# A change to a kernel

A Trainium2 kernel in raw Bass. Each change is traced through the code before it is run; then its result is given, and at the end why.

## The inputs

From the reference program:

~~~python
D_MODEL = 1024
BATCH = 1
SEQ = 512
DEPTH = 1
DEC_BATCH = 1
DEC_SEQ = 1024
PAST_LEN = 128
ATT_HEADS = 4
ATT_QK_DIM = 64
ATT_V_DIM = 2 * ATT_QK_DIM
ATT_WIDTH = ATT_HEADS * ATT_V_DIM
Q_BLOCK = 128
HG_HEADS = 4
HG_K = 128
HG_V = 128
HG_WIDTH = HG_HEADS * HG_V
HG_CHUNK = 64
MIX_WIDTH = ATT_WIDTH + HG_WIDTH
IN_SPLITS = (ATT_HEADS * 2 * ATT_QK_DIM, ATT_HEADS * 2 * ATT_QK_DIM, ATT_WIDTH,
             HG_HEADS * HG_K, HG_HEADS * HG_K, HG_HEADS * HG_K, HG_WIDTH, HG_WIDTH)
IN_WIDTH = sum(IN_SPLITS)
N_EXPERTS = 16
EC_CAPACITY = 2
EXPERT_FF = 1024
EPS = 1e-6
kernel_name = 'hybrid_diffattn_hgrn2_ec_encoder'
_drawn_inputs = setup_inputs
def setup_inputs(seed: int = 0) -> dict:
    key = jax.random.key(seed)
    ks = jax.random.split(key, 20)
    nrm = jax.random.normal
    f32 = jnp.float32
    return {
        'x_prompt': nrm(ks[0], (BATCH, SEQ, D_MODEL), f32),
        'x_sample': nrm(ks[1], (DEC_BATCH, DEC_SEQ, D_MODEL), f32),
        'norm_mix_g': 1.0 + 0.02 * nrm(ks[2], (DEPTH, D_MODEL), f32),
        'w_in': nrm(ks[3], (DEPTH, D_MODEL, IN_WIDTH), f32) * D_MODEL ** -0.5,
        'lambda_q1': 0.1 * nrm(ks[4], (DEPTH, ATT_QK_DIM), f32),
        'lambda_k1': 0.1 * nrm(ks[5], (DEPTH, ATT_QK_DIM), f32),
        'lambda_q2': 0.1 * nrm(ks[6], (DEPTH, ATT_QK_DIM), f32),
        'lambda_k2': 0.1 * nrm(ks[7], (DEPTH, ATT_QK_DIM), f32),
        'diff_subln_g': 1.0 + 0.02 * nrm(ks[8], (DEPTH, ATT_V_DIM), f32),
        'hgrn_lb': 0.5 * nrm(ks[9], (DEPTH, 2, HG_HEADS * HG_K), f32),
        'hgrn_norm_g': 1.0 + 0.02 * nrm(ks[10], (DEPTH, HG_V), f32),
        'w_out': nrm(ks[11], (DEPTH, MIX_WIDTH, D_MODEL), f32) * MIX_WIDTH ** -0.5,
        'norm_ffn_g': 1.0 + 0.02 * nrm(ks[12], (DEPTH, D_MODEL), f32),
        'w_router': nrm(ks[13], (DEPTH, D_MODEL, N_EXPERTS), f32) * D_MODEL ** -0.5,
        'w_gate': nrm(ks[14], (DEPTH, N_EXPERTS, D_MODEL, EXPERT_FF), f32) * D_MODEL ** -0.5,
        'w_up': nrm(ks[15], (DEPTH, N_EXPERTS, D_MODEL, EXPERT_FF), f32) * D_MODEL ** -0.5,
        'w_down': nrm(ks[16], (DEPTH, N_EXPERTS, EXPERT_FF, D_MODEL), f32) * EXPERT_FF ** -0.5,
        'final_norm_g': 1.0 + 0.02 * nrm(ks[17], (D_MODEL,), f32),
    }
def setup_inputs(seed=0):
    import zlib
    import numpy as np
    out = dict(_drawn_inputs(seed))
    spreads = {}
    factors = {'lambda_k1': 3.092,
     'lambda_q2': 3.058,
     'diff_subln_g': 4.29,
     'hgrn_norm_g': 4.728,
     'norm_ffn_g': 4.133,
     'final_norm_g': 2.872}
    for name, (base, spread) in spreads.items():
        noise = np.random.default_rng([zlib.crc32(name.encode()), seed]).standard_normal(out[name].shape)
        drawn = base * np.exp(spread * noise) if base else spread * noise
        out[name] = __import__('jax').numpy.asarray(drawn.astype(out[name].dtype))
    for name, factor in factors.items():
        out[name] = (out[name] * factor).astype(out[name].dtype)
    return out
~~~

## The kernel

This version passes the check below. Parts that the changes do not touch are left out, as marked.

~~~python
import itertools
from contextlib import ExitStack, contextmanager
from dataclasses import dataclass
import numpy as np
import concourse.bass as bass
from concourse import mybir
F32 = mybir.dt.float32
F32R = mybir.dt.float32r
I32 = mybir.dt.int32
U32 = mybir.dt.uint32
ALU = mybir.AluOpType
ACT = mybir.ActivationFunctionType
AX_X = mybir.AxisListType.X
P = 128
D = 1024
DT = D // P
# ... lines 17 to 20 left out
T_SAMPLE, T_PROMPT = 1024, 512
N_TOK = T_SAMPLE + T_PROMPT
COL_AQ, COL_AK, COL_AV, COL_HQ, COL_HFF, COL_HFB, COL_HI, COL_HG = range(0, 8 * BLK, BLK)
HALF = DT // 2
CUTS = 2
EXPERTS = 16
FF = 1024
FT = FF // P
CAP_SAMPLE, CAP_PROMPT = 2 * T_SAMPLE // EXPERTS, 2 * T_PROMPT // EXPERTS
# ... lines 30 to 33 left out
GROUPS = [0, 32, 64]
# ... lines 35 to 38 left out
def level_masks():
# ... lines 40 to 43 left out
    for k in range(1, 6):
        half = 1 << (k - 1)
# ... lines 46 to 55 left out
        self.sem, self.end = sem, 0
class Signal:
    def __init__(self, line, per, ahead=True, times=HEADS):
        self.sem, self.per = line.sem, per
# ... lines 60 to 62 left out
    def at(self, i, k):
        return i * self.per + (self.start + k + 1)
# ... lines 65 to 90 left out
def keep_clock(pe, bank, ident, count):
    for _ in range(count):
        pe.matmul(bank[:, 0:P], ident[:], ident[:], start=True, stop=True)
class Rounds:
    def __init__(self, sem, table, table_last, shares, index):
        self.sem, self.shares, self.index = sem, shares, index
        rows = lambda first, end: slice(GROUPS[first], GROUPS[end] + EXPERTS)
# ... lines 98 to 106 left out
    def step(self, dve, n):
        rows, table, column, what = self.steps[n]
# ... lines 109 to 121 left out
def build(nc, x_s, x_p, g_mix, w_in, lq1, lk1, lq2, lk2, subln, lb_cols, hg_norm, w_out, g_ffn,
          w_router, w_gate, w_up, w_down, g_final, masks_in, dist_in, ident_in, out_p, out_s):
    h2_dram = nc.dram_tensor("h2_rows", (N_TOK, D), F32, kind="Internal").ap()
    y_dram = nc.dram_tensor("y_rows", (N_TOK, D), F32, kind="Internal").ap()
    turned_dram = nc.dram_tensor("turned_rows", (D, T_PROMPT), F32, kind="Internal").ap()
    with ExitStack() as whole:
        keep = lambda name, shape, dt=F32: whole.enter_context(nc.sbuf_tensor(name, shape, dt))
        psum = whole.enter_context(nc.psum_tensor("psum", [P, 8 * BLK], F32))
        banks = [psum[:, b * BLK:(b + 1) * BLK] for b in range(8)]
        ident = keep("ident", [P, P])
        aff, aff_last = keep("aff", [CHOICE_ROWS, T_SAMPLE // 2]), keep("aff_last", [CHOICE_ROWS, HALF_P])
        shares, index = keep("shares", [CHOICE_ROWS, P]), keep("index", [CHOICE_ROWS, P], U32)
        index_cols, gate_cols = keep("index_cols", [P, 3, EXPERTS], I32), keep("gate_cols", [P, 2, EXPERTS])
# ... lines 135 to 140 left out
class Constants:
    def __init__(self, nc, ctx, sem, ident, minus_half, aff, shares, ins):
        keep = lambda name, shape: ctx.enter_context(nc.sbuf_tensor(name, shape, F32))
        self.ins, self.ident, self.minus_half, self.aff, self.shares = ins, ident, minus_half, aff, shares
# ... lines 145 to 156 left out
    def load_ident(self, sp):
        sp.dma_start(self.ident[:], self.ins["ident"]).then_inc(self.ident_in, 16)
# ... lines 159 to 222 left out
def mixer_memory(nc, ctx):
    sb = lambda name, shape, dt=F32: ctx.enter_context(nc.sbuf_tensor(name, shape, dt))
# ... lines 225 to 277 left out
        m.gate, m.at = of[f"gate{end}"], of[f"at{end}"]
# ... lines 279 to 286 left out
    p.turned = [tile.rearrange("p (n c) -> p n c", c=P) for tile in spare[6:8]]
# ... lines 288 to 291 left out
def normalise(sem, g, T, x, g_mix, consts, tiles, mem, before=None, turned_dram=None):
# ... lines 293 to 298 left out
    turned, hi_done, lo_done = (signal(name, 2 * NT) for name in ("turned", "hi_done", "lo_done"))
# ... lines 300 to 307 left out
    def tensor(pe):
        def body(step):
            kind, t = step
            if kind == "turn":
                if g == 0 and t == 0:
                    pe.wait_ge(consts.ident_in, 16)
                pe.wait_ge(scaled.sem, scaled.at(0, t))
                for b in range(2):
                    if t >= len(tiles):
                        read = hi_done if before else lo_done
                        pe.wait_ge(read.sem, read.at(0, 2 * (t - len(tiles)) + b))
                    elif before:
                        pe.wait_ge(before.signals["lo_done"].sem, before.signals["lo_done"].last(0))
                    for n in range(4):
                        mm = pe.transpose(bank(t, b)[:, n * P:(n + 1) * P],
                                          mem.h[t % H][:, (4 * b + n) * P:(4 * b + n + 1) * P], consts.ident[:])
                    mm.then_inc(turned.sem, 1)
        return body
    def scalar(act):
        def body(step):
            kind, t = step
            if kind == "square":
                act.wait_ge(x_in[t].sem, x_in[t].last(0))
                if t:
                    act.wait_ge(squared.sem, squared.at(0, t - 1))
                act.activation(mem.junk[:], mem.xt[t][:], ACT.Square, accum_out=ss[:, t:t + 1]).then_inc(squared.sem, 1)
            elif kind == "split" and before:
                if t >= 2:
                    act.wait_ge(stored[t % 2], 16 * (t // 2))
                for b in range(2):
                    act.wait_ge(turned.sem, turned.at(0, 2 * t + b))
                    act.copy(mem.turned[t % 2][:, 4 * b:4 * b + 4, :], chunked(bank(t, b))).then_inc(hi_done.sem, 1)
                act.wait_ge(hi_done.sem, hi_done.at(0, 2 * t + 1))
                act.dma_start(turned_dram.rearrange("(n p) c -> p n c", p=P)[:, :, t * P:(t + 1) * P],
                              mem.turned[t % 2]).then_inc(stored[t % 2], 16)
            elif kind == "split":
                for b in range(2):
                    act.wait_ge(turned.sem, turned.at(0, 2 * t + b))
                    act.copy(mem.hT_hi[:, 4 * b:4 * b + 4, t * P:(t + 1) * P], chunked(bank(t, b))).then_inc(hi_done.sem, 1)
        return body
    def vector(dve):
        def body(step):
            kind, t = step
            if kind == "square":
                dve.wait_ge(squared.sem, squared.at(0, t))
                dve.tensor_scalar(ms[:, t:t + 1], ss[:, t:t + 1], 1.0 / D, EPS, ALU.mult, ALU.add).then_inc(summed.sem, 1)
            elif kind == "scale":
                if t == 0:
                    dve.wait_ge(g_in.sem, g_in.last(0))
                dve.wait_ge(powed.sem, powed.at(0, t))
                if t >= H:
                    dve.wait_ge(turned.sem, turned.at(0, 2 * (t - H) + 1))
                dve.scalar_tensor_tensor(mem.h[t % H][:], mem.xt[t][:], rstd[:, t:t + 1], mem.g_row[:],
                                         ALU.mult, ALU.mult).then_inc(scaled.sem, 1)
            elif kind == "split" and not before:
                for b in range(2):
                    dve.wait_ge(hi_done.sem, hi_done.at(0, 2 * t + b))
                    part = (slice(None), slice(4 * b, 4 * b + 4), slice(t * P, (t + 1) * P))
                    dve.tensor_tensor(mem.hT_lo[part], chunked(bank(t, b)), mem.hT_hi[part].bitcast(F32),
                                      ALU.subtract).then_inc(lo_done.sem, 1)
        return body
    def gpsimd(pool):
        def body(step):
            kind, t = step
            if kind == "square":
                pool.wait_ge(summed.sem, summed.at(0, t))
                pool.tensor_tensor(rstd[:, t:t + 1], ms[:, t:t + 1], consts.minus_half[:, 0:1], ALU.pow).then_inc(powed.sem, 1)
        return body
    return Heads(None, (), (load, load_g), tensor, scalar, vector, gpsimd, {"lo_done": lo_done, "g_in": g_in, "stored": stored})
def unpack(sem, turned_dram, mem, before):
# ... lines 378 to 381 left out
    half_of = lambda part, q: of(mem.hT_halves[part][2 * q // HALF], q % (HALF // 2))
# ... lines 383 to 387 left out
    def scalar(act):
        def body(step):
            q = step[1]
            act.wait_ge(loaded[q], 16)
            if 2 * q >= HALF:
                act.wait_ge(summed.sem, summed.last(HEADS - 1))
            act.copy(half_of(0, q), of(mem.hT_raw, q)).then_inc(hi_done.sem, 1)
        return body
    def vector(dve):
        def body(step):
            q = step[1]
            dve.wait_ge(hi_done.sem, hi_done.at(0, q))
            dve.tensor_tensor(half_of(1, q), of(mem.hT_raw, q), half_of(0, q).bitcast(F32),
                              ALU.subtract).then_inc(lo_done.sem, 1)
# ... lines 402 to 405 left out
class Projection:
    def __init__(self, sem, T, cols, ring, by_dve, banks, w_in, mem, before=None, rows=None):
        self.by_block = before is None
        self.cols, self.ring, self.mem, self.banks, self.before, self.rows = cols, ring, mem, banks, before, rows
# ... lines 410 to 458 left out
    def multiply(self, pe, j, u, b, part, first):
        tile, half = divmod(u, 2)
# ... lines 461 to 464 left out
        if self.rows and first and not self.by_block and (u, b, part) == (1, 0, 0):
            pe.wait_ge(self.rows.sem, self.rows.last(0))
        if half == 0 and part == 0:
# ... lines 468 to 470 left out
            if self.rows and first and u == 0:
                if self.by_block and b == 0:
                    pe.wait_ge(self.rows.sem, self.rows.at(0, 2 * BC - 1))
                elif self.by_block:
                    pe.wait_ge(self.rows.sem, self.rows.last(0))
                elif b == 0:
                    pe.wait_ge(self.rows.sem, self.rows.at(0, HALF // 2 - 1))
# ... lines 478 to 538 left out
def mix(nc, ctx, x_s, x_p, g_mix, w_in, lq1, lk1, lq2, lk2, subln, lb_cols, hg_norm, w_out, g_ffn, w_router,
        masks_in, dist_in, ident_in, ident, minus_half, psum, banks, aff, aff_last, shares, index, index_cols, gate_cols, h2_dram, y_dram, turned_dram):
    sem = ctx.enter_context(semaphores(nc, "m"))
    consts = Constants(nc, ctx, sem, ident, minus_half, aff, shares,
# ... lines 543 to 553 left out
    o = project_out(sem, (x_s, x_p), w_out, g_ffn, w_router, consts, banks, mem_o, aff, aff_last, shares, index, index_cols, gate_cols, h2_dram, y_dram, u_p.signals["lo_done"], h_p, a_p)
# ... lines 555 to 564 left out
        at = joined[1].index(("h", step)) + 1
# ... lines 566 to 576 left out
        elif step[1] not in (0, 11):
            crossing += [("h", s) for n in range(CUTS) for s in h_p.proj.piece(CUTS * (step[1] - 1) + n)]
        crossing += at_step.get(step, ())
    at_tile = {("split", 2): [("split", 0)], ("split", 3): [("split", 1)], ("turn", 5): [("unit", 0, 0, 0)],
               ("turn", 6): [("unit", 0, 0, 1)], ("turn", 7): [("unit", 1, 0, 0)], ("split", 7): [("unit", 1, 0, 1)]}
# ... lines 582 to 596 left out
        def heads(body, steps, units, then=None, lone_steps={}, other=tile):
# ... lines 598 to 692 left out
def hgrn(sem, g, T, w_in, masks_in, consts, banks, mem, after, rows):
    plain, sem = sem, lambda name: plain(f"h_{name}")
    NT, NB = T // P, T // BLK
    ident, lb, one_minus_lb, hg_g, carried, minus_half = (
        consts.ident, consts.lb, consts.one_minus_lb, consts.hg_g, consts.carried, consts.minus_half)
    X, FAR, TURN = banks[0:4], banks[4], banks[5]
    V, Q, FF_, FB, G = range(5)
    proj = Projection(sem, T, [COL_HI, COL_HQ, COL_HFF, COL_HFB, COL_HG], 5, [Q, G], banks[6:8], w_in, mem,
# ... lines 701 to 772 left out
        at = BLK - (BLK >> (k - 1))
# ... lines 774 to 888 left out
    def scalar(act):
        start_signals(act, [proj.hi, proj.land_act, q_taken, v_rows, far_placed, k_rows, squared])
        taken = {V: v_turned, Q: q_taken, FF_: gates, FB: gates, G: gate_taken}
        def body(step, i, j):
# ... lines 893 to 905 left out
            elif kind == "start":
# ... lines 907 to 909 left out
                for d in range(2):
                    act.copy(mem.q[d][:, 0:T], mem.land[Q][:, 0:T]).then_inc(q_taken.sem, 1)
# ... lines 912 to 943 left out
    def vector(dve):
# ... lines 945 to 947 left out
        def level(d, b, k, i):
# ... lines 949 to 952 left out
            half = 1 << (k - 1)
# ... lines 954 to 1049 left out
    def gpsimd(pool):
        start_signals(pool, [k_made, gate_taken, placed, powed, *decayed])
        carry = Carrier(pool, carried[1], minus_half)
# ... lines 1053 to 1059 left out
        def body(step, i, j):
            kind = step[0]
            if kind == "start":
                all_mixed(pool)
                pool.wait_ge(o_summed.sem, o_summed.last(i - 1))
                for d in range(2):
                    pool.wait_ge(gates.sem, gates.at(i, d))
                    carry()
                    pool.tensor_scalar(mem.k[d][:, 0:T], mem.f1[d][:, 0:T], -1.0, 1.0, ALU.mult,
                                       ALU.add).then_inc(k_made.sem, 1)
                pool.wait_ge(squared.sem, squared.last(i - 1))
                decays(i, 0)
                pool.wait_ge(proj.land_dve.sem, proj.land_dve.at(i, 2 * NB - 1))
                pool.wait_ge(mixed.sem, mixed.last(i - 1))
                carry()
                pool.tensor_copy(mem.gate[:, 0:T], mem.land[G][:, 0:T]).then_inc(gate_taken.sem, 1)
            elif kind == "level":
                b, k = step[1:]
                if k == 7 and b + 1 < NB:
                    for d in range(2):
                        pool.wait_ge(updated[d].sem, updated[d].at(i, 8 * b + 7))
                    decays(i, b + 1)
            elif kind == "diag":
                b = step[1]
                pool.wait_ge(summed_up.sem, summed_up.at(i, 4 * b + 3))
                pool.wait_ge(gate_taken.sem, gate_taken.at(i, 0))
                for n, z in enumerate(range(0, P, 32)):
                    pool.wait_ge(placed.sem, placed.at(i, 4 * b + n - 1))
                    carry(slice(z, z + 32))
                    pool.tensor_copy(mem.at[z:z + 32, b * BC:(b + 1) * BC, z:z + 32],
                                     mem.masked[z:z + 32, 0, :, :]).then_inc(placed.sem, 1)
            elif kind == "mean":
                b = step[1]
                pool.wait_ge(placed.sem, placed.last(i))
                pool.wait_ge(mean.sem, mean.at(i, b))
                pool.wait_ge(normed.sem, normed.at(i, b - NB))
                cols = slice(BC * b, BC * (b + 1))
                pool.tensor_tensor(rstd[:, cols], ms[:, cols], minus_half[:, 0:BC], ALU.pow).then_inc(powed.sem, 1)
# ... lines 1098 to 1101 left out
def attention(sem, g, T, w_in, dist_in, consts, banks, mem, before):
    plain, sem = sem, lambda name: plain(f"a_{name}")
    NT, NB = T // P, T // BLK
    ident, slope_cols, neg_lam, att_g, carried, minus_half = (
        consts.ident, consts.slope_cols, consts.neg_lam, consts.att_g, consts.carried, consts.minus_half)
    TURN, OUT = banks[4], banks[5]
    Q, K, V = range(3)
# ... lines 1109 to 1174 left out
    first = [("pieces", n) for n in range(last)]
    first[4 * NB:4 * NB] = [("take", 0), ("take", 1)]
    first = beside_at(first, proj)
# ... lines 1178 to 1338 left out
    def vector(dve):
        carry = Carrier(dve, carried[0], minus_half)
        start_signals(dve, [proj.lo, slopes, taken, biased, ratio, weighed, scales, rescaled, normed, mixed])
        def body(step, i, j):
# ... lines 1343 to 1345 left out
            elif kind == "take":
# ... lines 1347 to 1364 left out
                dve.tensor_copy(slope_now, slope_cols[:, 1, bass.ds(j, 1)]).then_inc(slopes.sem, 1)
# ... lines 1366 to 1422 left out
        def body(step, i, j):
            kind = step[0]
            if kind == "mean":
                b = step[1]
                pool.wait_ge(scales.sem, scales.at(i, 4 * b + 3))
                pool.wait_ge(normed.sem, normed.at(i, b - 1))
                pool.tensor_tensor(rstd[:, 0:BC], ms[:, 8:8 + BC], minus_half[:, 0:BC], ALU.pow).then_inc(powed.sem, 1)
# ... lines 1430 to 1433 left out
def project_out(sem, xs, w_out, g_ffn, w_router, consts, banks, mem, aff, aff_last, shares, index, index_cols, gate_cols, h2_dram, y_dram, rows, before_h, before):
    NT = N_TOK // P
    ident, minus_half = consts.ident, consts.minus_half
# ... lines 1437 to 1444 left out
    turned, h_turned, logits = plain("turned"), plain("h_turned"), plain("logits")
# ... lines 1446 to 1454 left out
    def mixed_half(u):
        tile, half = u // 2, 1 - u % 2
        return mem.mixT[tile][:, half * HALF:(half + 1) * HALF, :]
    one, two, three = (slice(first, first + EXPERTS) for first in GROUPS)
# ... lines 1459 to 1465 left out
    def rows_of(t):
        group, at = divmod(t, BC)
        first = GROUPS[group]
# ... lines 1469 to 1492 left out
            tiles.append(("split", 2 * t + 2))
# ... lines 1494 to 1496 left out
            tiles.append(("turn", 0))
# ... lines 1498 to 1502 left out
            tiles.append(("turn", t - 1))
# ... lines 1504 to 1514 left out
            tiles.append(("rows", t))
        if t + 1 < NT:
            tiles.append(("split", 2 * t + 3))
# ... lines 1518 to 1525 left out
    def late_loads(sp):
# ... lines 1527 to 1533 left out
        for t in range(NT + 1):
# ... lines 1535 to 1542 left out
            if t:
# ... lines 1544 to 1547 left out
                sp.dma_start(h2_dram[at:at + P, :], h2[(t - 1) % 2][:]).then_inc(h_out[(t - 1) % 2], 16)
# ... lines 1549 to 1551 left out
    def tensor(pe):
        def body(step):
# ... lines 1554 to 1577 left out
            elif kind == "turn":
                pe.wait_ge(normed, t + 1)
                for b in range(2):
# ... lines 1581 to 1585 left out
                    mm.then_inc(turned, 1)
# ... lines 1587 to 1598 left out
            elif kind == "place":
# ... lines 1600 to 1602 left out
                pe.transpose(TURNED[0:EXPERTS, 0:P], a_row, ident[:]).then_inc(shares_turned, 1)
# ... lines 1604 to 1606 left out
            elif kind == "merge":
# ... lines 1608 to 1613 left out
                rows = (one, three)[t]
# ... lines 1615 to 1618 left out
    def scalar(act):
        def body(step):
# ... lines 1621 to 1632 left out
            elif kind == "weights":
                n = t
                act.wait_ge(w_in[slot[n]], 16 * (slot[:n].count(slot[n]) + 1))
                if n == 0:
                    act.wait_ge(rows.sem, rows.last(0))
# ... lines 1638 to 1642 left out
            elif kind == "turn":
                for b in range(2):
                    act.wait_ge(turned, 2 * t + b + 1)
# ... lines 1646 to 1669 left out
        def body(step):
            kind, t = step[0:2]
            if kind == "mean":
                pool.wait_ge(mean, t + 1)
                pool.tensor_tensor(rstd[:, t:t + 1], ms[:, t:t + 1], minus_half[:, 0:1], ALU.pow).then_inc(powed, 1)
            elif kind == "back":
                pool.wait_ge(chosen.sem, chosen.ends[1])
                pool.tensor_copy(back_index[one, :], index[two, 0:P][:, ::-1]).then_inc(backed, 1)
                pool.tensor_copy(index_f[one, :], index[one, 0:P]).then_inc(backed, 1)
                pool.tensor_copy(index_f[three, low], index[three, FIRST]).then_inc(backed, 1)
            elif kind == "merge" and t == 0:
                at, _, _, _, ((to, _),) = lists[0]
                pool.wait_ge(merged_s, 2)
                pool.tensor_tensor(apart[at], apart[at], later[at], ALU.mult).then_inc(moved_s, 1)
                pool.wait_ge(moved_s, 1)
                pool.tensor_tensor(index_f[to], index_f[at], apart[at], ALU.add).then_inc(moved_s, 1)
            elif kind == "split":
                u = t
                pool.wait_ge(m_hi, u + 1)
                pool.tensor_tensor(mem.w_lo[:, u % 2, :, :], mixed_half(u),
                                  mem.w_hi[:, u % 2, :, :].bitcast(F32), ALU.subtract).then_inc(m_lo, 1)
        return body
    def vector(dve):
        def body(step):
# ... lines 1694 to 1712 left out
            elif kind == "norm":
                dve.wait_ge(powed, t + 1)
                if t >= 2:
                    dve.wait_ge(h_out[t % 2], 16 * (t // 2))
                    dve.wait_ge(turned, 2 * (t - 1))
# ... lines 1718 to 1735 left out
            elif kind == "merge" and t == 0:
                dve.wait_ge(backed, 4)
                at, first, second, before, ((to, _),) = lists[0]
                dve.tensor_tensor(later[at], second, first, ALU.is_gt).then_inc(merged_s, 1)
                dve.scalar_tensor_tensor(apart[at], back_index[at], float(before), index_f[at], ALU.add,
                                         ALU.subtract).then_inc(merged_s, 1)
                dve.tensor_tensor(best[to], first, second, ALU.max).then_inc(merged_s, 1)
            elif kind == "merge" and t == 1:
                dve.wait_ge(chosen.sem, chosen.ends[2])
                dve.tensor_copy(back_index[three, low], index[three, LAST][:, ::-1]).then_inc(merged_p, 1)
                at, first, second, before, results = lists[1]
                dve.tensor_tensor(later[at], second, first, ALU.is_gt).then_inc(merged_p, 1)
# ... lines 1748 to 1750 left out
                for to in results:
                    dve.tensor_tensor(best[to], first, second, ALU.max).then_inc(merged_p, 1)
# ... lines 1753 to 1757 left out
                of = slice(0, EXPERTS)
                dve.wait_ge(columns_turned, 1)
                dve.tensor_copy(index_cols[:, 1, :], SUMS[0][0][:, of]).then_inc(columns, 1)
                dve.tensor_copy(gate_cols[:, 1, :], SUMS[0][1][:, of]).then_inc(columns, 1)
                dve.wait_ge(columns_turned, 2)
                dve.tensor_scalar(index_cols[:, 0, :], SUMS[1][0][:, of], float(T_SAMPLE), None, ALU.add).then_inc(columns, 1)
                dve.tensor_copy(index_cols[:, 2, :], SUMS[1][0][:, of]).then_inc(columns, 1)
                dve.tensor_copy(gate_cols[:, 0, :], SUMS[1][1][:, of]).then_inc(columns, 1)
        return body
    return Heads(None, (early, beside, tiles), (early_loads, late_loads), tensor, scalar, vector, gpsimd, {})
def experts(nc, ctx, w_gate, w_up, w_down, g_final, ident, minus_half, psum, banks, index_cols, gate_cols, h2_dram, y_dram, out_p, out_s):
    RAW, PARTS, PAIRS, UNITS = 8, 4, EXPERTS // 2, 3 * DT
# ... lines 1770 to 1775 stand in the diff
    with ExitStack() as c:
        sem = c.enter_context(semaphores(nc, "e"))
        sb = lambda name, shape, dt=F32: c.enter_context(nc.sbuf_tensor(name, shape, dt))
        raw = sb("raw", [P, RAW, FF])
        w_hi, w_lo = sb("we_hi", [P, PARTS, FF], F32R), sb("we_lo", [P, PARTS, FF], F32R)
        rows_p, rows_s = sb("rows_p", [P, D]), sb("rows_s", [P, D])
# ... lines 1782 to 1784 left out
        hid_both, hid_lo = hid_parts[:, :, 0:2 * CAP_PROMPT], hid_parts[:, :, CAP_PROMPT:CAP_PROMPT + SLOTS]
        hid_hi = {slice(0, CAP_PROMPT): hid_parts[:, :, 0:CAP_PROMPT],
                  slice(CAP_PROMPT, SLOTS): hid_parts[:, :, CAP_PROMPT + SLOTS:]}
        sample_slots = slice(CAP_PROMPT, SLOTS)
        silu, hid = sb("silu", [P, FT, SLOTS]), sb("hid", [P, FT, SLOTS])
        low_rows = sb("low_rows", [CAP_PROMPT, D])
        result_p, result_s = sb("result_p", [CAP_PROMPT, D]), sb("result_s", [P, D])
        carried_act = sb("carried_act", [P, 1])
        carried_pool = sb("carried_pool", [P, 6])
        index_p = sb("index_p", [CAP_PROMPT, 2], I32)
# ... lines 1795 to 1797 left out
        late_s, late_p = sb("late_s", [P, 2, D]), sb("late_p", [CAP_PROMPT, 2, D])
        ss, ms, rstd = (sb(name, [P, NT + 2 * LATE]) for name in ("ss", "ms", "rstd"))
        when = {**{q: u for q, u in enumerate(of_tiles)}, **{NT + 2 * f + part: us[part] for f, us in enumerate(of_late) for part in range(2)}}
        in_turn = sorted(when, key=lambda q: when[q]) + [NT + 2 * LATE - 1, NT + 2 * LATE - 2]
        rank = {q: n + 1 for n, q in enumerate(in_turn)}
# ... lines 1803 to 1813 left out
        turned = Signal(sem("turned"), 2 * 4)
        x_hi_made, x_lo_made = Signal(sem("x_hi_made"), 2 * 4), Signal(sem("x_lo_made"), 2 * 4)
# ... lines 1816 to 1821 left out
        gathered = Signal(sem("gathered"), 32 + 16, ahead=False)
# ... lines 1823 to 1828 left out
        def half(p, stage):
            first = (p + {"gate": 0, "up": 1, "down": 0, "turn": 1}[stage]) % 2
            return banks[4 * first:4 * first + 4]
        def pair_of_banks(p, stage, b):
            first = 4 * ((p + {"gate": 0, "up": 1}[stage]) % 2) + 2 * b
            both = psum[:, first * BLK:(first + 2) * BLK].rearrange("p (n c) -> p n c", c=BLK)
# ... lines 1835 to 1837 left out
        def pair_steps(i, late, last):
            out = []
            after = {Q - 1: ("gate", 0), Q: ("silu", 0), 2 * Q - 1: ("up", 0), 2 * Q: ("high", 0), 2 * Q + 1: ("low", 0),
                     3 * Q - 1: ("gate", 1), 3 * Q: ("silu", 1), 4 * Q - 1: ("up", 1), 4 * Q: ("high", 1), 4 * Q + 1: ("low", 1)}
            for p in range(2):
                for n in range(UNITS):
                    ahead = n + PARTS - 1
                    if ahead < UNITS:
                        out.append(("split", i, p, ahead))
                    elif not (last and p == 1):
                        out.append(("split", *next_of(i, p), ahead - UNITS))
                    out.append(("unit", i, p, n))
                    if n in after:
                        out.append((after[n][0], i, p, after[n][1]))
                    if n == 4 * Q + 2 and not (last and p == 1):
                        out.append(("turn", *next_of(i, p)))
                    if late:
                        u = (2 * i + p - FIRST_LATE) * UNITS + n
                        out += [(kind, i, p, q) for later, kind in enumerate(("square", "mean", "norm")) for q in beside(u, later)]
# ... lines 1857 to 1866 stand in the diff
                    body(*step)
            for i in range(LOOPED, PAIRS):
                for step in pair_steps(i, True, i == PAIRS - 1):
                    body(*step)
        TILE = 2 * CAP_PROMPT + CAP_SAMPLE
        two_tiles = lambda bank: bank[:].rearrange("p (n c) -> p n c", c=TILE)
        def turned_parts(p, parts, tiles):
            if p == 0:
                return [(parts[0][:, tiles, :], slice(CAP_PROMPT, TILE)), (parts[1][:, tiles, 0:CAP_PROMPT], slice(0, CAP_PROMPT))]
            return [(parts[1][:, tiles, CAP_PROMPT:SLOTS], slice(2 * CAP_PROMPT, TILE))]
        with nc.Block() as block:
            @block.sync
            def _(sp):
# ... lines 1880 to 1891 left out
                    to = out_s[t * P:(t + 1) * P, :] if t < T_SAMPLE // P else out_p[t * P - T_SAMPLE:(t + 1) * P - T_SAMPLE, :]
                    sp.wait_ge(normed, rank[t])
                    sp.dma_start(to, y[:, s, :]).then_inc(y_out[s], 16)
                def loads(i, late):
                    for p in range(2):
# ... lines 1897 to 1903 stand in the diff
                                w, h = (w_gate, w_up)[n // Q % 2], n // (2 * Q)
                                at = (n % Q) * 2 * P
                                src = w[0, bass.ds(e, 1), at:at + 2 * P, h * BLK:(h + 1) * BLK].rearrange("e (a p) f -> p (e a) f", p=P)
                                to = raw[:, s, :].rearrange("p (a f) -> p a f", f=BLK)
                            else:
                                at = (n - 4 * Q) * P
                                src, to = w_down[0, bass.ds(e, 1), at:at + P, :].rearrange("e p f -> p e f"), raw[:, s:s + 1, :]
# ... lines 1911 to 1926 left out
            def _(pe):
                start_signals(pe, [used, turned])
                def body(kind, i, p, n=None):
                    if kind == "gather":
                        if p == 0:
                            keep_clock(pe, half(p, "gate")[0], ident, 28)
                    elif kind == "turn":
                        pe.wait_ge(gathered.sem, gathered.at(i, 16 * p + 31))
                        pe.wait_ge(product.sem, product.at(i, 4 * p - 1))
                        for b, bank in enumerate(half((p - 1) % 2, "turn")):
                            for k in range(2):
                                at = (2 * b + k) * P
                                if p == 0:
# ... lines 1940 to 1953 stand in the diff
                                pe.wait_ge(gate_sum.sem, gate_sum.at(i, 4 * p + 1))
                            elif n == 3 * Q:
                                pe.wait_ge(up_sum.sem, up_sum.at(i, 4 * p + 1))
                            for a in range(2):
                                k = 2 * (n % Q) + a
# ... lines 1959 to 1964 stand in the diff
                                                   stop=(k == DT - 1), skip_group_check=True)
                        else:
                            k = n - 4 * Q
                            if k % 2 == 0:
                                pe.wait_ge(hid_lo_made.sem, hid_lo_made.at(i, 4 * p + k // 2))
                            if k == 0:
                                pe.wait_ge(gate_sum.sem, gate_sum.at(i, 4 * p + 3))
                            out = half(p, "down")
                            a, b = hid_hi[sample_slots][:, k, :], hid_lo[:, k, sample_slots]
                            both = hid_both[:, k, :]
                            for h in range(2):
                                u, v = (w[:, s, h * BLK:(h + 1) * BLK] for w in (w_hi, w_lo))
                                first, last = k == 0, k == FT - 1
                                pe.matmul(out[2 + h][:], a, u, start=first, stop=False)
                                pe.matmul(out[2 + h][:], a, v, start=False, stop=False)
                                pe.matmul(out[2 + h][:], b, u, start=False, stop=last)
                                pe.matmul(out[h][:], both, u, start=first, stop=False)
# ... lines 1982 to 1985 left out
            def _(act):
                start_signals(act, [hi, x_hi_made, gate_first, up_first, silued, hid_hi_made, scaled_low, scaled_s])
                def body(kind, i, p, n=None):
                    if kind == "split":
                        s = n % RAW
                        act.wait_ge(raw_in[s].sem, raw_in[s].at(i, 16 * (p * (UNITS // RAW) + n // RAW) + 15))
                        act.wait_ge(used.sem, used.at(i, p * UNITS + n - PARTS))
                        act.copy(w_hi[:, n % PARTS, :], raw[:, s, :]).then_inc(hi.sem, 1)
                    elif kind == "turn":
                        act.wait_ge(used.sem, used.at(i, p * UNITS - FT - 1))
                        for b, bank in enumerate(half((p - 1) % 2, "turn")):
                            act.wait_ge(turned.sem, turned.at(i, 4 * p + b))
# ... lines 1998 to 2000 left out
                    elif kind == "gate":
                        act.wait_ge(used.sem, used.at(i, p * UNITS + (2 * n + 1) * Q - 1))
# ... lines 2003 to 2006 left out
                    elif kind == "up":
                        act.wait_ge(used.sem, used.at(i, p * UNITS + (2 * n + 2) * Q - 1))
                        for b in range(2):
                            e = 4 * p + 2 * n + b
                            act.wait_ge(hid_lo_made.sem, hid_lo_made.at(i, e - 4))
                            act.copy(hid[:, 2 * (e % 4):2 * (e % 4) + 2, :], pair_of_banks(p, "up", b)[0]).then_inc(up_first.sem, 1)
# ... lines 2013 to 2025 left out
                    elif kind == "result":
# ... lines 2027 to 2029 left out
                        for h in range(2):
                            act.activation(low_rows[:, h * BLK:(h + 1) * BLK], half(p, "down")[h][CAP_PROMPT:P, :], ACT.Copy,
                                           scale=gate_cols[CAP_PROMPT:P, 0, bass.ds(2 * i + p, 1)]).then_inc(scaled_low.sem, 1)
                        for h in range(2):
                            act.activation(result_s[:, h * BLK:(h + 1) * BLK], half(p, "down")[2 + h][:], ACT.Copy,
                                           scale=gate_cols[:, 1, bass.ds(2 * i + p, 1)]).then_inc(scaled_s.sem, 1)
                    elif kind == "square":
# ... lines 2037 to 2046 left out
                        rows = rows_at(q)
                        act.activation(junk[0:rows.shape[0], :], rows, ACT.Square, accum_out=column(ss, q)).then_inc(squared, 1)
                    elif kind == "last":
                        act.wait_ge(used.sem, used.at(i, p * UNITS + UNITS - 1))
                        act.wait_ge(scaled_p.sem, scaled_p.at(i, 2 * p - 1))
                        for h in range(2):
                            act.activation(low_rows[:, h * BLK:(h + 1) * BLK], half(p, "down")[h][CAP_PROMPT:P, :], ACT.Copy,
                                           scale=gate_cols[CAP_PROMPT:P, 0, EXPERTS - 1:EXPERTS]).then_inc(scaled_low.sem, 1)
# ... lines 2055 to 2058 left out
            def _(dve):
                start_signals(dve, [lo, x_lo_made, gate_sum, up_sum, product, hid_lo_made, scaled_p])
                def body(kind, i, p, n=None):
# ... lines 2062 to 2065 left out
                    elif kind == "turn":
                        for b, bank in enumerate(half((p - 1) % 2, "turn")):
# ... lines 2068 to 2071 left out
                            made.then_inc(x_lo_made.sem, 1)
                    elif kind == "gate":
                        for b in range(2):
                            e = 4 * p + 2 * n + b
                            part = silu[:, 2 * (e % 4):2 * (e % 4) + 2, :]
                            second = pair_of_banks(p, "gate", b)[1]
                            dve.wait_ge(gate_first.sem, gate_first.at(i, e))
                            dve.tensor_tensor(part, part, second, ALU.add).then_inc(gate_sum.sem, 1)
                    elif kind == "up":
                        for b in range(2):
                            e = 4 * p + 2 * n + b
                            part = hid[:, 2 * (e % 4):2 * (e % 4) + 2, :]
                            second = pair_of_banks(p, "up", b)[1]
                            dve.wait_ge(up_first.sem, up_first.at(i, e))
                            dve.tensor_tensor(part, part, second, ALU.add).then_inc(up_sum.sem, 1)
# ... lines 2087 to 2108 left out
                    elif kind == "norm":
                        rows = rows_at(n)
# ... lines 2111 to 2113 left out
                        dve.scalar_tensor_tensor(rows, rows, column(rstd, n), g_row[0:rows.shape[0], :],
                                                 ALU.mult, ALU.mult).then_inc(normed, 1)
                    elif kind == "last":
                        of_p, of_s = in_turn[-2:]
                        f, e = LATE - 1, slice(EXPERTS - 1, EXPERTS)
                        dve.wait_ge(used.sem, used.at(i, p * UNITS + UNITS - 1))
                        dve.wait_ge(late_in[f % 2][1], 16 * (f // 2 + 1))
                        for h in range(2):
                            part = rows_at(of_p)[:, h * BLK:(h + 1) * BLK]
                            dve.scalar_tensor_tensor(part, half(p, "down")[h][0:CAP_PROMPT, :], gate_cols[0:CAP_PROMPT, 0, e], part,
# ... lines 2124 to 2130 left out
                        for h in range(2):
                            part = rows_at(of_s)[:, h * BLK:(h + 1) * BLK]
                            dve.scalar_tensor_tensor(part, half(p, "down")[2 + h][:], gate_cols[:, 1, e], part,
# ... lines 2134 to 2136 left out
                            body("norm", i, p, q)
                run(dve, body)
            @block.gpsimd
            def _(pool):
                start_signals(pool, [indexed, written])
# ... lines 2142 to 2162 stand in the diff
                        pool.wait_ge(scaled_p.sem, scaled_p.at(i, 2 * p + 1))
                        pool.wait_ge(scaled_s.sem, scaled_s.at(i, 2 * p + 1))
                        carry()
                        for rows, index in ((result_p, index_p), (result_s, index_s)):
                            pool.indirect_dma_start(y_dram, bass.IndirectOffsetOnAxis(ap=index[:, p:p + 1], axis=0), rows[:], None,
                                                    compute_op=ALU.add).then_inc(scattered.sem, 16)
                        pool.wait_ge(scattered.sem, scattered.at(i, 32 * p + 31))
                        pool.sem_inc(written.sem, 1)
# ... lines 2171 to 2173 left out
                def fetch(f):
                    e = FIRST_LATE + f - (f == LATE - 1)
                    pool.wait_ge(written.sem, written.at(e // 2, e % 2))
                    column_of = slice(FIRST_LATE + f, FIRST_LATE + f + 1)
                    for part, (rows, of) in enumerate(((late_s, index_cols[:, 1, column_of]), (late_p, index_cols[0:CAP_PROMPT, 0, column_of]))):
                        if f >= 2:
                            pool.wait_ge(late_out[f % 2][part], 16 * (f // 2))
                        pool.indirect_dma_start(rows[:, f % 2, :], None, y_dram, bass.IndirectOffsetOnAxis(ap=of, axis=0)
                                                ).then_inc(late_in[f % 2][part], 16)
                def put(f, parts=(0, 1)):
                    column_of = slice(FIRST_LATE + f, FIRST_LATE + f + 1)
# ... lines 2185 to 2187 left out
                    of_parts = ((late_s, out_s, index_cols[:, 1, column_of]), (late_p, out_p, index_cols[0:CAP_PROMPT, 2, column_of]))
                    for part in parts:
                        rows, to, of = of_parts[part]
# ... lines 2191 to 2193 left out
                        pool.indirect_dma_start(to, bass.IndirectOffsetOnAxis(ap=of, axis=0), rows[:, f % 2, :], None
                                                ).then_inc(late_out[f % 2][part], 16)
                def late_steps(f):
                    begin, end = (0 if f == 0 else f * UNITS + 5), (f + 1) * UNITS + 5
                    of_items = [(power, q) for q in in_turn if q in when and begin <= when[q] < end]
                    if f == LATE - 2:
                        return [(fetch, 0), (fetch, 1)] + of_items
# ... lines 2201 to 2207 stand in the diff
                        body("result", i, p)
                        body("gather", i + 1, p)
                for f in range(LATE):
                    i, p = divmod(FIRST_LATE + f, 2)
                    for act_of, n in late_steps(f):
                        act_of(n)
                    if f < LATE - 1:
                        body("result", i, p)
                        if i + 1 < PAIRS:
                            body("gather", i + 1, p)
# ... lines 2218 to 2245 left out
~~~

## The check

Each version is built for the chip and then run in the instruction-level simulator with its race detector on. The run must end, and the outputs must be finite and agree with the reference within bounds. A version can fail by a data race, a semaphore race, a deadlock, NaN or inf, wrong values, a read of memory that it has not written, or a refusal by the build. The simulator fills memory that was never written with NaN and refuses most reads of bytes that still belong to an earlier tile.

## Change 1, to the kernel above

~~~diff
--- before.py
+++ after.py
@@ -1770,6 +1770,7 @@
     Q = DT // 2
     LATE, SLOTS_Y, NT = 4, 4, N_TOK // P
     FIRST_LATE = EXPERTS - LATE
+    AHEAD = 2
     LOOPED = FIRST_LATE // 2
     of_tiles = [16, 19, 22, 25, 28, 40, 43, 46, 49, 52, 71, 73]
     of_late = [(66, 67), (75, 76), (90, 91)]
@@ -1857,10 +1858,12 @@
                 out.append(("last" if last and p == 1 else "result", i, p))
             return out
         def run(eng, body):
-            body("gather", 0, 0)
-            for n in range(PARTS - 1):
+            body("gather", 0, 0, "first")
+            for n in range(AHEAD):
                 body("split", 0, 0, n)
-            body("turn", 0, 0)
+            body("turn", 0, 0, "first")
+            for n in range(AHEAD, PARTS - 1):
+                body("split", 0, 0, n)
             body("gather", 0, 1)
             with eng.Fori(0, LOOPED) as i:
                 for step in pair_steps(i, False, False):
@@ -1897,7 +1900,7 @@
                         e = 2 * i + p if late else sp.snap(2 * i + p)
                         for n in range(UNITS):
                             sp.wait_ge(lo.sem, lo.at(i, p * UNITS + n - RAW))
-                            if p == 0 and n == PARTS - 1:
+                            if p == 0 and n == AHEAD:
                                 sp.wait_ge(gathered.sem, gathered.at(0, 31))
                             s = n % RAW
                             if n < 4 * Q:
@@ -1940,14 +1943,14 @@
                                     pe.transpose(bank[:, k * TILE:k * TILE + 2 * CAP_PROMPT], rows_p[:, at:at + P], ident[:])
                                 mm = pe.transpose(bank[:, k * TILE + 2 * CAP_PROMPT:(k + 1) * TILE], rows_s[:, at:at + P], ident[:])
                             mm.then_inc(turned.sem, 1)
+                        if n == "first":
+                            keep_clock(pe, half(0, "up")[0], ident, 16)
                     elif kind == "unit":
                         s = n % PARTS
                         pe.wait_ge(lo.sem, lo.at(i, p * UNITS + n))
                         if n < 4 * Q:
                             stage, h = ("gate", "up")[n // Q % 2], n // (2 * Q)
-                            if n == 0:
-                                pe.wait_ge(x_lo_made.sem, x_lo_made.at(i, 4 * p + 3))
-                            elif n == Q:
+                            if n == Q:
                                 pe.wait_ge(scaled_p.sem, scaled_p.at(i, 2 * p - 1))
                                 pe.wait_ge(scaled_s.sem, scaled_s.at(i, 2 * p - 1))
                             elif n == 2 * Q:
@@ -1959,6 +1962,8 @@
                                 for m in range(HALF):
                                     at = slice(a * BLK + m * P, a * BLK + (m + 1) * P)
                                     out = half(p, stage)[m]
+                                    if n == a == 0:
+                                        pe.wait_ge(x_lo_made.sem, x_lo_made.at(i, 4 * p + m))
                                     pe.matmul(out[:, 0:2 * SLOTS], w_hi[:, s, at], x_parts[p][:, k, :, :], start=(k == 0),
                                               stop=False, skip_group_check=True)
                                     mm = pe.matmul(out[:, SLOTS:2 * SLOTS], w_lo[:, s, at], x_hi[p][:, k, :], start=False,
@@ -2142,21 +2147,25 @@
                 carry = Carrier(pool, carried_pool, minus_half)
                 def body(kind, i, p, n=None):
                     if kind == "gather":
-                        pool.wait_ge(turned.sem, turned.at(i, 4 * p - 1))
-                        carry()
+                        if n == "first":
+                            pool.indirect_dma_start(rows_s[:], None, h2_dram, bass.IndirectOffsetOnAxis(ap=index_cols[:, 1, 0:1], axis=0)
+                                                    ).then_inc(gathered.sem, 16)
+                        else:
+                            pool.wait_ge(turned.sem, turned.at(i, 4 * p - 1))
+                            carry()
                         e = bass.ds(2 * i + p, 1)
                         pool.tensor_copy(index_p[:, p:p + 1], index_cols[0:CAP_PROMPT, 0, e]).then_inc(indexed.sem, 1)
                         pool.tensor_copy(index_s[:, p:p + 1], index_cols[:, 1, e]).then_inc(indexed.sem, 1)
                         if p == 0:
-                            for n, (half_of, second) in enumerate(((slice(0, CAP_PROMPT), 1), (slice(CAP_PROMPT, P), 0))):
-                                if n:
+                            for at, (half_of, second) in enumerate(((slice(0, CAP_PROMPT), 1), (slice(CAP_PROMPT, P), 0))):
+                                if at:
                                     pool.wait_ge(indexed.sem, indexed.at(i, 2))
                                 pool.tensor_copy(index_both[half_of, :], index_cols[half_of, 0, bass.ds(2 * i + second, 1)]
                                                  ).then_inc(indexed.sem, 1)
                         pool.wait_ge(indexed.sem, indexed.at(i, 2 * p + 3))
                         carry()
                         for rows, index in ((rows_p, index_both[:]), (rows_s, index_s[:, p:p + 1])):
-                            if p == 0 or rows is rows_s:
+                            if (p == 0 or rows is rows_s) and not (n == "first" and rows is rows_s):
                                 pool.indirect_dma_start(rows[:], None, h2_dram, bass.IndirectOffsetOnAxis(ap=index, axis=0)
                                                         ).then_inc(gathered.sem, 16)
                     elif kind == "result":
@@ -2201,7 +2210,7 @@
                     if f == LATE - 1:
                         return [(put, 0), (fetch, 2), (put, 1), (fetch, 3)] + of_items + [(put, 2)]
                     return of_items
-                body("gather", 0, 0)
+                body("gather", 0, 0, "first")
                 body("gather", 0, 1)
                 with pool.Fori(0, LOOPED) as i:
                     for p in range(2):
~~~

### Trace

1. The hunks in the diff's order:
 - `AHEAD = 2` is new.
 - `run` passes `"first"` to gather(0,0) and turn(0,0), and issues splits 0 and 1, the turn, split 2, then gather(0,1).
 - The `sp` wait on `gathered` moves from n = 3 to n = 2.
 - PE adds 16 clock matmuls after the first turn, into `half(0, "up")[0]`.
 - PE drops the n = 0 wait on `x_lo_made` for 4p+3.
 - PE gains a wait for 4p+m before each bank at n = a = 0.
 - The first pool gather fetches `rows_s` through `index_cols[:, 1, 0:1]` ahead of the copies and without the `turned` wait and `carry()`. A loop variable becomes `at`, and the later `rows_s` gather is skipped for `"first"`.
 - The pool's direct call passes `"first"`.

2. Order in `run`. ACT and DVE still take splits 0, 1, 2 in ascending order, so `hi` and `lo` keep their numbering. The loop resumes at `ahead = n + PARTS - 1` = 3, 4, …, and at n = 21 the next expert's split 0 follows (UNITS = 24, `ahead - UNITS` over the next ones). With AHEAD = 2 and PARTS - 1 = 3, the second range is just n = 2, so no unit is missed or doubled. The printed parts of the ACT and DVE turn branches do not use n; some lines of them are left out, and they had been called with n of None.

3. Does the moved turn close a cycle? The chain is: `sp` loads units 0 and 1 and stops at n = 2 for `gathered.at(0, 31)`. The pool's first gathers depend on no weight. PE's turn needs `gathered` and `product.at(0, -1)`, which DVE's `start_signals` covers. ACT's turn needs `used.at(0, -9)`, covered by PE's start, and `turned`. ACT's split 2 then needs raw slot 2, which `sp` loads once the gathers land, independently of ACT. DVE's split 2 follows ACT's. PE's unit 0 needs `lo` 0 and the `x_lo_made` counts, both issued on DVE before split 2. No edge returns; this closes. In later trips the `sp` wait is still for trip 0's value and is already met.

4. `gathered` counts: `per` is 48 and `ahead=False`. In trip 0 the early `rows_s` gather adds 16 and the `rows_p` gather adds 16, giving 32; p = 1 adds 16 on `rows_s`, giving 48. The loop condition `(p == 0 or rows is rows_s) and not (n == "first" and rows is rows_s)` leaves exactly `rows_p` in the first call. Later trips have n = None and issue 2 + 1, so still 48.
 Can 32 be met early by mixed increments? Both DMAs must post all 16, because the third DMA waits for `turned.at(0, 3)`, which PE raises only after its own wait for 32. The Trainium skill's DMA page warns that two DMAs on one semaphore can fill each other's counts; here only their sum is awaited.

5. The renamed variable. Formerly `n` was overwritten inside the p == 0 loop; with the name kept, `n == "first"` would have become false at the later test. The rename to `at` leaves n intact. `if at:` waits for `indexed.at(i, 2)`, the third increment (index_p, index_s, first half), before the second half is copied. The final wait 2p+3 is the fourth for p = 0 and the sixth for p = 1; the number of copies is unchanged.

6. The early indirect DMA. Is its index written, and legal? `index_cols` is I32 and its `[:, 1, :]` column is written by DVE in the mixer's `tensor_copy(index_cols[:, 1, :], ...)`. The same form, `index_cols[:, 1, column_of]`, serves `fetch`. The value for e = 0 equals what `index_s[:, 0:1]` would hold. `h2_dram` was stored by the mixer.
 Does dropping `turned.at(0, -1)` lose an order? At trip 0 that value comes from PE's `start_signals` in this same block and guards nothing older; it stood for earlier reads of `rows_s`, and none exist. What orders the mixer with this block lies in left-out lines, but the pool's old first copy of `index_cols` depended on the same boundary.
 `index_s[:, 0:1]` is still copied, and the scatter at "result" follows the indexed wait. The tiny copies that follow write `index_p`, `index_s` and `index_both`, none of which the flying DMA touches.

7. `rows_s` overwrite. The p = 1 gather writes `rows_s` after `turned.at(0, 3)`; PE's transposes of `rows_s` were raised into `turned` bank by bank, and four increments cover all eight blocks. Closed. The skipped `carry()` only stands before copies that no longer await `turned`; the one after the `indexed` wait remains. `Carrier`'s body is left out.

8. The new clock matmuls. `half(0, "up")` has first = (0+1)%2 = 1, so `[0]` is bank 4. The turn for p = 0 uses `half((0-1)%2, "turn")` = `half(1, "turn")`: (1+1)%2 = 0, so banks 0..3. ACT and DVE thus read banks 0..3 while PE writes bank 4. Bank 4 is next written by the "up" units at n = Q = 4 with `start=(k == 0)`, on the same queue, and PSUM writes of TensorE land in issue order by the Trainium skill's PSUM page. No reader touches bank 4 before those. `ident` is already used by PE. No stale sum can survive, as k = 0 overwrites.

9. The split `x_lo_made` wait. At unit 0, a = 0, k = 2*(0%4)+0 = 0, so the operands `x_parts[p][:, 0]` and `x_hi[p][:, 0]` come from turn bank b = 0 (it holds tiles 0 and 1). The m = 0 wait is `at(i, 4p)`, the b = 0 increment. Output bank m equals turn bank m: for p = 0 gate is banks 0..3 and the turn banks 0..3; for p = 1 gate is banks 4..7 and the turn `half(0, "turn")` banks 4..7. So is bank m still being read when matmul m starts? DVE raises count m on the last instruction of bank m, `made.then_inc(x_lo_made.sem, 1)`; its queue is strict FIFO.
 ACT also reads bank m for `x_hi`. The DVE wait on `x_hi_made` is in left-out lines; DVE's low part must subtract the made `x_hi`, and the signal has the matching 4 counts per turn.

10. Later reads of unit 0: a = 1 needs tile 1, from b = 0. Unit 1 needs tiles 2 and 3 (b = 1), and by then m = 3 has awaited all four. Unit 3 ends at tile 7, b = 3. At p = 1, middle trip i = 3, the waits are 4+m within the trip's eight, so numbering holds; the last trip is the same. While PE writes bank 0, DVE may read bank 1, a different bank. The changed `if n == Q` keeps the other branches of the chain intact.

11. Weighing: no counter mismatch, cycle or unordered access shows. The riskiest new access is the gate matmul into bank m while later turn banks are still being drained; `x_lo_made.at(i, 4 * p + m)` closes it. The early gather is closed by the 32-count wait in PE's turn. The forecast is that it passes, with leftover doubt from the unseen `Carrier` and DVE turn lines.

Verdict before the run: it passes the check (chance of passing: 88 in 100).

### Result

The version failed with a data race.

~~~text
RaceCondition: Serialization hazard (Pool instruction with Q7 core 4 reading SBUF partitions 64-79 then Pool instruction with Q7 core 0 reading SBUF partitions 64-79): the earlier instruction completes at semaphore $126 >= 16 and engine Pool has only waited for $126 >= 0 when the current instruction issues; two Q7 cores both reading, or both writing, the same 16 SBUF partitions at the same time can corrupt data and hang the Pool engine (seen on trn2 hardware). Make the Pool engine wait for the earlier instruction's completion before it issues the current one.
Earlier instruction:
I-19009 :  PL DMACopy out=[dt.float32@rows_s_set:[[1024, 128], [1, 1024]]] in=[dt.float32@h2_rows_set:[[1024, 1536], [1, 1024]], dt.int32@index_cols_set+16:[[48, 128], [1, 1]], R[Pool_last_index_19007]] queue=qPoolDynamic mode=Copy oob_is_err=True cce_op=AluOpType.bypass single_packet=False ant_dge_precooked=False  update:S[e_gathered]+=16
Current instruction:
I-19014 :  PL TensorCopy wait:S[e_indexed]>=9 out=[dt.int32@index_both_set+64:[[1, 64], [1, 1]]] in=[dt.int32@index_cols_set+3072:[[48, 64], [1, 1]]]  update:S[e_indexed]++1
~~~

## Trying a fix

The message pairs two reads of `index_cols` on partitions 64-79. The earlier instruction, the hoisted `rows_s` gather, reads `index_cols[:, 1, 0:1]` from partition 0, so Q7 core 4 serves them. The current one, the second-half copy into `index_both`, starts at partition 64, so core 0 serves them. Its wait `indexed.at(i, 2)`, printed as `>=9`, covers three copies but not the DMA, which completes at `gathered` 16. The line that issues the gather before the copies set this off; step 6 weighed only what the copies write. The Pool engine must wait for 16 before that copy. The other first-call copies start at partition 0 and keep the DMA's core mapping. The p = 1 gather waits on `turned`, raised after PE's wait for 32. Waiting at the copy keeps the early gather.

~~~diff
--- before.py
+++ after.py
@@ -2161,4 +2161,6 @@
                                 if at:
                                     pool.wait_ge(indexed.sem, indexed.at(i, 2))
+                                    if n == "first":
+                                        pool.wait_ge(gathered.sem, gathered.at(i, 15))
                                 pool.tensor_copy(index_both[half_of, :], index_cols[half_of, 0, bass.ds(2 * i + second, 1)]
                                                  ).then_inc(indexed.sem, 1)
~~~

With `ahead=False`, `gathered.at(0, 15)` is 16, exactly what the early DMA adds. Only that DMA is in flight at the wait, and the `rows_p` gather is issued after it, so the count cannot be filled by another. The early DMA needs nothing from the waiting engine, so no cycle arises, and no count changes. The remaining doubt is a second fault hidden behind this one, in the left-out `Carrier` or turn lines. Chance of passing: 85 in 100.

The patched version passed the check.

The pass confirms that a wait for `gathered` at 16 before the upper copy closes the reported race, and shows no second fault; the patched version was not run on a chip. It cures the fault. It gives up one overlap: the first `rows_p` gather now starts only after the `rows_s` gather has landed. Issuing the upper copy first and waiting for it before the early DMA could keep both in flight, but no run tested that.

## Why change 1 failed

The rule comes from the message: two Q7 cores may not both read, or both write, the same 16 SBUF partitions at once. Before the change, no gather of this block preceded the copies of gather(0,0), and in later trips `turned.at(i, 4 * p - 1)` covers the earlier gathers. A chip would be at risk too: the hazard is real on trn2, and the Trainium skill's GPSIMD page says consecutive Pool instructions are no barrier between Q7 cores.

The trace in hindsight. Step 6 went wrong. It closed the early DMA with "The tiny copies that follow write `index_p`, `index_s` and `index_both`, none of which the flying DMA touches". Only the copies' destinations were compared, and their shared source was passed over.

Step 5 quoted the clue and missed its purpose. In `if at:` the wait on `indexed.at(i, 2)` stands between copies that write separate buffers or halves. The `index_s` copy reads `index_cols` from partition 0 and the second half copy from partition 64, so that wait keeps different cores off the same partitions. A new 128-partition reader on another semaphore is outside it. Step 11 repeated the error with "The early gather is closed by the 32-count wait in PE's turn": that wait orders PE's reads of the gathered rows, not the pool's own copies issued right after the DMA. Its statement that no unordered access shows was false for the same reason.

Step 6's argument about `turned.at(0, -1)` is sound but beside the point: the value is met from the start and cannot cover a DMA issued in the same call. The bank, `x_lo_made` and count arithmetic of steps 4 and 8 to 10 stands, and the patched version, which adds one wait and no increment, leaves it unchanged.

To carry over. When a Pool indirect DMA with a 128-partition index is moved ahead of Pool copies, compare the partitions and start partition of its index read with those of each following Pool copy's input, whatever tensor it reads; where the starts put different cores on shared partitions, look for a wait or an explicit drain by the Pool engine that covers the DMA's completion, directly or through another engine's signal.
